# A change to a kernel

A Trainium2 kernel in raw Bass. Each change is traced through the code before it is run; then its result is given, and at the end why.

## The inputs

From the reference program:

~~~python
D_MODEL = 1024
BATCH = 1
SEQ = 512
DEPTH = 2
HEAD_DIM = 64
NSA_HEADS = 8
NSA_KV_GROUPS = 2
NSA_HPG = NSA_HEADS // NSA_KV_GROUPS
CMP_LEN = 32
CMP_STRIDE = 16
CMP_HIDDEN = 256
SEL_BLOCK = 64
SEL_TOPK = 16
WINDOW = 512
NSA_QBLOCK = 64
FORCE_BONUS = 1e4
GLA_HEADS = 4
GLA_DK = 32
GLA_DV = 64
GLA_RANK = 16
GLA_TAU = 16.0
GLA_CHUNK = 64
SG_GROUPS = 4
SG_CH = 64
SG_CHUNK = 128
NSA_W = NSA_HEADS * HEAD_DIM
GLA_W = GLA_HEADS * GLA_DV
SG_W = SG_GROUPS * SG_CH
D_MIX = NSA_W + GLA_W + SG_W
KV_W = NSA_KV_GROUPS * HEAD_DIM
IN_SIZES = (NSA_W, KV_W, KV_W, KV_W, KV_W, KV_W, KV_W, NSA_HEADS * 3,
            GLA_HEADS * GLA_DK, GLA_HEADS * GLA_DK, GLA_W, GLA_RANK, GLA_W, 2 * SG_W)
D_IN = sum(IN_SIZES)
D_FF = -(-8 * D_MODEL // (3 * 256)) * 256
ROPE_THETA = 10000.0
NORM_EPS = 1e-6
DEPTH_2 = 1
GRID_W = 64
CTX_LEN = 256
Q_BLOCK = 128
DIFF_HEADS = 4
DIFF_V_DIM = 2 * HEAD_DIM
DIFF_WIDTH = DIFF_HEADS * DIFF_V_DIM
GQA_Q_HEADS = 8
GQA_KV_HEADS = 2
def setup_inputs(seed=0):
    out = dict(first_inputs(seed))
    for name, value in second_inputs(seed + 1).items():
        if name != "x":
            out[name + "_2"] = value
    return out
def setup_inputs(seed=0):
    import zlib
    import numpy as np
    out = dict(_drawn_inputs(seed))
    spreads = {}
    factors = {'attn_norm': 4.719,
     'cmp_pos_k': 8.0,
     'cmp_pos_v': 3.573,
     'gla_b_up': 5.949,
     'gla_norm': 8.0,
     'sg_ln_g': 8.0,
     'sg_ln_b': 8.0,
     'ffn_norm': 4.953,
     'final_norm': 2.759,
     'b_mod_2': 6.382,
     'norm1_g_2': 8.0,
     'norm2_g_2': 8.0,
     'diff_lq1_2': 8.0,
     'diff_lk1_2': 8.0,
     'diff_lq2_2': 5.757,
     'diff_lk2_2': 3.771,
     'diff_subln_g_2': 8.0,
     'gqa_q_norm_g_2': 8.0,
     'gqa_k_norm_g_2': 8.0,
     'peer_wq_2': 3.835,
     'peer_subkeys_2': 3.808,
     'peer_u_2': 4.279,
     'peer_v_2': 3.805,
     'final_norm_g_2': 2.838}
    for name, (base, spread) in spreads.items():
        noise = np.random.default_rng([zlib.crc32(name.encode()), seed]).standard_normal(out[name].shape)
        drawn = base * np.exp(spread * noise) if base else spread * noise
        out[name] = __import__('jax').numpy.asarray(drawn.astype(out[name].dtype))
    for name, factor in factors.items():
        out[name] = (out[name] * factor).astype(out[name].dtype)
    return out
~~~

## The kernel

This version passes the check below. Parts that the changes do not touch are left out, as marked.

~~~python
import itertools
from contextlib import ExitStack
import numpy as np
import concourse.bass as bass
from concourse import mybir
F32 = mybir.dt.float32
F32R = mybir.dt.float32r
BF16 = mybir.dt.bfloat16
U32 = mybir.dt.uint32
ALU = mybir.AluOpType
ACT = mybir.ActivationFunctionType
AX_X = mybir.AxisListType.X
# ... lines 13 to 15 left out
S = 512
# ... lines 17 to 22 left out
NC_BLK = (S - 32) // 16 + 1
# ... lines 24 to 39 left out
def sbuf(nc, shape, dt):
    return nc.sbuf_tensor(f"sbuf{next(NAMES)}", shape, dt)
def psum(nc, shape, dt):
    return nc.psum_tensor(f"psum{next(NAMES)}", shape, dt)
class Sems:
    def __init__(self, nc, ctx):
        self.nc, self.ctx = nc, ctx
    def one(self, name, credit=0):
        handle = self.ctx.enter_context(self.nc.semaphore(f"{name}_{next(NAMES)}"))
# ... lines 49 to 152 left out
def turn_and_project(nc, C, weight, src, x, gate=None, up=None):
    with ExitStack() as ctx:
# ... lines 155 to 161 left out
        turned, highs, lows, high_done, low_done, mm_done, added = [sem.one(x) for x in (
            "turned", "highs_made", "lows_made", "high_done", "low_done", "mm_done", "added")]
# ... lines 164 to 173 left out
        def _(pe):
# ... lines 175 to 180 left out
            for m in range(KT):
                s = m % 2
                pe.wait_ge(low_done, m + 1)
                if m >= 2:
                    pe.wait_ge(added, m - 1)
# ... lines 186 to 189 left out
        def _(act):
# ... lines 191 to 200 left out
            for m in range(1, KT):
                heighten(m)
                if up is not None and m >= 3:
                    act.wait_ge(added, m - 2)
                    up.norm.scalar(act, x, m - 3)
            if up is not None:
                up.first_high(act)
                for m in range(KT - 3, KT - 1):
                    act.wait_ge(added, m + 1)
                    up.norm.scalar(act, x, m)
        @block.vector
        def _(dve):
# ... lines 213 to 222 left out
            for m in range(KT):
# ... lines 224 to 227 left out
                nc.vector.scalar_tensor_tensor(x[:, m, :], acc[:, m % 2, :], by, x[:, m, :], ALU.mult, ALU.add
                                               ).then_inc(added, 1)
# ... lines 230 to 235 left out
def down_and_modulation(nc, C, A, l, w, w_landed, w_high, w_low, x_high, x_low, x, ring, mod):
# ... lines 237 to 240 left out
    with ExitStack() as ctx:
# ... lines 242 to 245 left out
        high_done, low_done, mm_done, added = [sem.one(x) for x in ("high_done", "low_done", "mm_done", "added")]
# ... lines 247 to 268 left out
        def _(pe):
# ... lines 270 to 277 left out
            for m in range(KT):
                s = m % 2
                if m >= 2:
                    pe.wait_ge(added, m - 1)
# ... lines 282 to 297 left out
        def _(dve):
# ... lines 299 to 319 left out
            for m in range(KT):
# ... lines 321 to 325 left out
                nc.vector.tensor_tensor(x[:, m, :], acc[:, m % 2, :], x[:, m, :], ALU.add).then_inc(added, 1)
# ... lines 327 to 329 left out
class LateNorm:
    def __init__(self, nc, ctx, C, gain_src, squares, high, low):
        self.nc, self.C, self.gain_src, self.squares, self.high, self.low = nc, C, gain_src, squares, high, low
        sem = Sems(nc, ctx)
        self.gain, self.inv = [ctx.enter_context(sbuf(nc, x, F32)) for x in ([P, KT], [P, S])]
        self.gain_landed, self.highs, self.lows, self.squared, self.summed, self.total_made, self.rooted, self.inverted = [
            sem.one(x) for x in ("gain_landed", "highs_made", "lows_made", "squared", "summed", "total_made", "rooted", "inverted")]
# ... lines 337 to 371 left out
class FeedForward:
    def __init__(self, nc, ctx, weight, norm, w_high, w_low):
        assert FT % 2 == 0
        self.nc, self.weight, self.norm, self.w_high, self.w_low = nc, weight, norm, w_high, w_low
        sem = Sems(nc, ctx)
        self.w = ctx.enter_context(sbuf(nc, [P, 2, KT * P], F32))
        self.w_landed, self.high_done = sem.two("w_landed"), sem.two("high_done")
        self.low_done, self.mm_done = sem.two("low_done", 1), sem.two("mm_done", 1)
# ... lines 380 to 397 left out
    def run(self, x, prod, a_high, a_low, load_next):
# ... lines 399 to 401 left out
        with ExitStack() as ctx:
# ... lines 403 to 446 left out
                    act.wait_ge(scaled[s], p + 1)
                    nc.scalar.activation(sig[:, s, :], sig[:, s, :], ACT.Silu).then_inc(gated[s], 1)
                    split_next(1)
                norm.scalar(act, x, KT - 1)
                norm.take_root(act, prod[:, 1, :], total[:, :])
                ahead(act, self.high, gate)
            @block.vector
            def _(dve):
                def multiply(p, s, split_next):
                    split_next(0)
                    dve.wait_ge(mm_done[0], 2 * p + s + 2)
                    dve.wait_ge(product[s], p + 1)
                    nc.vector.tensor_tensor(sig[:, s, :], acc[:, 2 * s, :], inv[:, :], ALU.mult).then_inc(scaled[s], 1)
                    split_next(1)
                    dve.wait_ge(kept[s], p + 1)
                    dve.wait_ge(gated[s], p + 1)
                    nc.vector.tensor_tensor(prod[:, s, :], sig[:, s, :], inv[:, :], ALU.mult).then_inc(scaled_gate[s], 1)
                    dve.wait_ge(scaled_gate[s], p + 1)
                    dve.wait_ge(mm_done[1], 2 * p + s + 2)
                    nc.vector.tensor_tensor(prod[:, s, :], prod[:, s, :], acc[:, 2 * s + 1, :],
                                            ALU.mult).then_inc(product[s], 1)
                    dve.wait_ge(product[s], p + 2)
                    nc.vector.tensor_copy(a_high[:, 2 * p + s, :], prod[:, s, :]).then_inc(rounded, 1)
                    dve.wait_ge(rounded, 2 * p + s + 1)
                    nc.vector.tensor_tensor(a_low[:, 2 * p + s, :], prod[:, s, :], a_high[:, 2 * p + s, :].bitcast(F32),
                                            ALU.subtract).then_inc(kept[s], 1)
                norm.vector(dve, x, KT - 1)
                norm.invert(dve, prod[:, 1, :])
# ... lines 475 to 482 stand in the diff
        self.kw = [min(P, keys - j * P) for j in range(self.kt)]
        self.q0 = [j * P if kind == "causal" else 0 for j in range(self.kt)]
        if kind == "small":
            self.pieces = [("small", None)]
        elif kind == "causal":
            self.pieces = [("row", t) for t in range(ST)]
        else:
            self.pieces = [("row", 0), ("row", 1), ("tails", 0), ("row", 2), ("row", 3), ("tails", 2)]
    def blocks(self, t):
        return t + 1 if self.kind == "causal" else self.kt
def running(counts):
    return [0] + list(itertools.accumulate(counts))
class Rows:
    def __init__(self, tiles, high, low, n):
        self.tiles, self.high, self.low, self.n = tiles, high, low, n
        self.results, self.used = len(tiles), len(tiles) * KT * P
    def loads(self, w):
        return [(w[:, m * KT * P:(m + 1) * KT * P], tile[0]) for m, tile in enumerate(self.tiles)]
    def finish(self, m):
        return self.tiles[m][1]
class Cols:
    def __init__(self, weight, width, dst, high, low, n):
        self.weight, self.width, self.dst, self.high, self.low, self.n = weight, width, dst, high, low, n
        self.each = min(S // width, n // P)
        self.results, self.used = n // P // self.each, KT * width
    def loads(self, w):
        return [(w[:, 0:self.used].rearrange("p (k c) -> p k c", k=KT), self.weight.rearrange("(k p) c -> p k c", p=P))]
    def finish(self, m):
        return "plain"
class Projection:
    Z = 4
    def __init__(self, nc, ctx, C, units, tables=(None, None, None), tables_landed=None, tables_need=0):
        self.nc, self.C, self.units = nc, C, units
        self.cos, self.sin, self.rot = tables
        self.tables_landed, self.tables_need = tables_landed, tables_need
        self.w = ctx.enter_context(sbuf(nc, [P, 2, max(x.used for x in units)], F32))
        self.w_landed = Sems(nc, ctx).two("w_landed")
        self.need, loaded = [], [0, 0]
        for u, unit in enumerate(units):
            loaded[u % 2] += len(unit.loads(self.w[:, u % 2, :]))
            self.need.append(16 * loaded[u % 2])
# ... lines 524 to 526 left out
    def run(self, front=None, late=None, x=None, x_landed=None, load_ahead=None):
# ... lines 528 to 531 left out
        res0 = running([unit.results for unit in units])
        how = [units[u].finish(m) for u, m in results]
        norms, ropes = running(["norm" in x for x in how]), running(["rope" in x for x in how])
# ... lines 535 to 772 left out
                        late.add(dve, k)
                for r in range(R + 2):
                    if r < R and first(r) and results[r][0] + 1 < U and (r or late is None):
                        lower(results[r][0] + 1)
                    if late is not None and r == 1:
                        late.invert(dve, root_row[:, :])
                        dve.wait_ge(late.inverted, 1)
                    if late is not None and 1 <= r <= by_rows:
                        scale(r - 1)
                    if front is not None:
                        front.vector(dve, r, total, late)
                    if 1 <= r < R + 1 and "norm" in how[r - 1]:
                        normalise(r - 1)
                    if r >= 2 and "rope" in how[r - 2]:
                        rotate(r - 2)
def warm_up(nc, C, bank):
    for _ in range(WARM):
        nc.tensor.matmul(bank[:, :], C.ident_r[:, :], C.ident_r[:, :].unsqueeze(1).to_broadcast([P, S // P, P]),
                         start=True, stop=True)
def attention(nc, C, items, q_src, k_src, v_src, n_q, n_k, n_v, keypad, dv, out, gates=None, own_mask=None, lam=None,
              subln=None, side=None):
    N = len(items)
    wide = dv == P
    HALVES = 2 if wide else 1
    NT = ST // HALVES
    W = dv + 1
    KTM = max(x.kt for x in items)
    RING, LEAD = 3 if side else 4, 2
    piece0 = running([len(x.pieces) for x in items])
    block0 = running([x.kt for x in items])
    qs_by = running([x.first_q for x in items])
# ... lines 804 to 810 stand in the diff
        sb = lambda shape, dt=F32: ctx.enter_context(sbuf(nc, shape, dt))
        q_in, k_in = sb([P, RING, S]), sb([P, RING, keypad])
        q_twice, q_low = sb([P, n_q, S], F32R), sb([HD + 1, n_q, S], F32R)
        k_both, k_one = sb([P, n_k, keypad], F32R), sb([HD + 1, n_k, keypad], F32R)
        v = sb([P, n_v, KTM, W])
        prob = sb([P, 2, KTM, S])
        rowmax, top = sb([P, 4, 2, ST]), sb([P, 4, ST])
        minus = sb([P, 4, ST], F32R)
        floor, rden, factor = sb([P, 2, ST]), sb([P, 2, ST]), sb([P, 2, ST])
        part = sb([P, 2, NT, dv])
        if wide:
            gain, squares = sb([P, P]), sb([P, ST, P])
            ssq, root, rms = sb([P, N // 2, ST]), sb([P, N // 2, ST]), sb([P, N // 2, ST])
        scores = ctx.enter_context(psum(nc, [P, 2, S], F32))
        shifted = ctx.enter_context(psum(nc, [P, 2, S], F32))
        summed = ctx.enter_context(psum(nc, [P, 3 if wide else SUMS + 1, S], F32))
        if not wide:
            sums_sb = sb([W, SUMS, S])
        row = ctx.enter_context(psum(nc, [P, S], F32))
        q_landed, k_landed = [[sem.one(f"{n}_landed{r}") for r in range(RING)] for n in "qk"]
        v_landed = [sem.one(f"v_landed{r}") for r in range(n_v)]
        (q_high, q_lowered, k_high, k_lowered, scores_made, max_read, minus_made, row_made, row_placed, shifted_made,
         exp_read, pv_done, pv_half, ones_set, floored, inverted, factored, taken, added, top_made, gain_landed,
         squared, rooted, scaled, sums_copied, sums_turned) = [
            sem.one(x) for x in (
                "q_high", "q_lowered", "k_high", "k_lowered", "scores_made", "max_read", "minus_made", "row_made",
                "row_placed", "shifted_made", "exp_read", "pv_done", "pv_half", "ones_set", "floored", "inverted",
                "factored", "taken", "added", "top_made", "gain_landed", "squared", "rooted", "scaled", "sums_copied", "sums_turned")]
        block = ctx.enter_context(nc.Block())
        def result(i, u):
            tiles = slice(u * NT, (u + 1) * NT)
            at = (i // 2 if wide else items[i].q) * dv
            return out[:, tiles, at:at + dv]
        @block.sync
        def _(sp):
            for i in range(N):
                x = items[i]
                if x.first_k:
# ... lines 849 to 851 left out
                    for half in range(2):
                        sp.dma_start(k_in[half * HD:(half + 1) * HD, r, 0:x.pad], k_src(x.k)).then_inc(k_landed[r], 16)
                if x.first_q:
# ... lines 855 to 857 left out
                    for half in range(2):
                        sp.dma_start(q_in[half * HD:(half + 1) * HD, r, :], q_src(x.q)).then_inc(q_landed[r], 16)
                if x.first_v:
                    at = v[0:x.keys, x.v, 0, 0:dv] if x.keys < P else v[:, x.v, 0:x.kt, 0:dv]
# ... lines 862 to 864 left out
                if i == 0 and wide:
                    sp.dma_start(gain[:, :], subln.to_broadcast([P, P])).then_inc(gain_landed, 16)
        @block.tensor
        def _(pe):
            def raw(i, n):
                x = items[i]
                kind, t = x.pieces[n]
                at = piece0[i] + n
                bank = at % 2
                if n == 0:
                    pe.wait_ge(q_high, qs_by[i] + x.first_q)
                    pe.wait_ge(k_lowered, ks_by[i] + x.first_k)
# ... lines 877 to 879 left out
                if kind == "small":
                    for t in range(ST):
                        nc.tensor.matmul(scores[:, bank, t * 32:t * 32 + x.pad], qt(t), k_both[:, x.k, 0:x.pad],
                                         start=True, stop=True)
                        mm = nc.tensor.matmul(scores[:, bank, t * 32:t * 32 + x.keys], C.ident_b[:, :],
                                              own_mask[0][:, t, 0:x.keys], start=False, stop=True, skip_group_check=True)
                elif kind == "row":
                    n = (t + 1) * P if x.kind == "causal" else min(S, x.keys)
                    mm = nc.tensor.matmul(scores[:, bank, 0:n], qt(t), k_both[:, x.k, 0:n], start=True, stop=True)
                    if x.kind == "causal":
                        mm = nc.tensor.matmul(scores[:, bank, n - P:n], C.ident_b[:, :], C.mask_q[:, :],
                                              start=False, stop=True, skip_group_check=True)
                else:
                    for u in range(2):
                        w = x.keys - S
                        mm = nc.tensor.matmul(scores[:, bank, u * w:(u + 1) * w], qt(t + u), k_both[:, x.k, S:x.keys],
# ... lines 896 to 905 left out
            def shift(i, j):
                x = items[i]
                at = block0[i] + j
                if j == 0:
                    pe.wait_ge(row_placed, i + 1)
                    pe.wait_ge(q_lowered, qs_by[i] + x.first_q)
                    pe.wait_ge(k_lowered, ks_by[i] + x.first_k)
# ... lines 913 to 918 left out
                if x.kind == "causal":
                    mm = nc.tensor.matmul(shifted[:, at % 2, x.q0[j]:x.q0[j] + P], C.ident_b[:, :], C.mask_k[:, :],
                                          start=False, stop=True, skip_group_check=True)
                if x.kind == "small":
                    mm = nc.tensor.matmul(to, C.ident_b[0:x.keys, 0:x.keys], own_mask[1][0:x.keys, :],
                                          start=False, stop=True, skip_group_check=True)
                mm.then_inc(shifted_made, 1)
            def values(i, t):
                x = items[i]
                u, tt = t // NT, t % NT
                half = HALVES * i + u
                if t == 0 and x.first_v:
                    pe.wait_ge(v_landed[x.v], 16)
                if tt == 0 and half >= 3:
                    pe.wait_ge(taken, half - 2)
                pe.wait_ge(exp_read, block0[i] + x.blocks(t))
                for j in range(x.blocks(t)):
                    mm = nc.tensor.matmul(summed[:, half % 3, tt * W:(tt + 1) * W], prob[0:x.kw[j], i % 2, j, t * P:(t + 1) * P],
# ... lines 937 to 942 left out
            def sums(i, j):
                x = items[i]
                if j == 0:
                    if x.first_v:
# ... lines 947 to 963 left out
            for i in range(LEAD):
                for n in range(len(items[i].pieces)):
# ... lines 966 to 968 left out
            for i in range(N):
                x = items[i]
                ahead = [] if i + LEAD >= N else list(range(len(items[i + LEAD].pieces)))
                late = [] if i == 0 else list(range(ST if wide else items[i - 1].kt))
                for j in range(x.kt):
                    shift(i, j)
                    if j == min(1, x.kt - 1) and i + 1 < N:
# ... lines 976 to 980 left out
                    for t in late[:-(-len(late) // left)]:
                        if wide:
# ... lines 983 to 986 left out
                    if j == x.kt - 1 and not wide and i >= 2:
# ... lines 988 to 990 left out
            for t in range(ST if wide else items[-1].kt):
                if wide:
                    values(N - 1, t)
                else:
                    sums(N - 1, t)
            if not wide:
                turn_sums(N - 2)
                turn_sums(N - 1)
        @block.vector
        def _(dve):
# ... lines 1001 to 1004 left out
            def maxima(i, steps=()):
                steps = list(steps)
                x = items[i]
                if i >= 4:
                    dve.wait_ge(minus_made, i - 3)
                for n, (kind, t) in enumerate(x.pieces):
# ... lines 1011 to 1013 left out
                    if kind == "small":
                        op = nc.vector.tensor_reduce(rowmax[:, i % 4, 0, :],
                                                     scores[:, bank, 0:ST * 32].rearrange("p (t n) -> p t n", n=32)
                                                     [:, :, 0:x.keys], AX_X, ALU.max)
                    elif kind == "row":
                        n = (t + 1) * P if x.kind == "causal" else min(S, x.keys)
# ... lines 1020 to 1025 left out
                        left = len(x.pieces) - (at - piece0[i])
                        for step in steps[:len(steps) // left]:
                            side.vector(dve, step)
                        steps = steps[len(steps) // left:]
                dve.wait_ge(max_read, piece0[i + 1])
                if i >= 4:
                    dve.wait_ge(row_made, i - 3)
                if x.kind == "full":
                    nc.vector.tensor_tensor(top[:, i % 4, :], rowmax[:, i % 4, 0, :], rowmax[:, i % 4, 1, :],
                                            ALU.max).then_inc(top_made, 1)
                    dve.wait_ge(top_made, i + 1)
                    most = top[:, i % 4, :]
                else:
                    most = rowmax[:, i % 4, 0, :]
                nc.vector.tensor_scalar(minus[:, i % 4, :], most, MAX_FLOOR, -1.0, ALU.max,
                                        ALU.mult).then_inc(minus_made, 1)
            def finish(i, u):
                x = items[i]
                half = HALVES * i + u
                w = half % 2
                if not wide:
                    dve.wait_ge(sums_turned, i + 1)
                elif u == HALVES - 1:
                    dve.wait_ge(pv_done, i + 1)
                else:
                    dve.wait_ge(pv_half, i + 1)
                got = summed[:, half % 3 if wide else SUMS, 0:NT * W].rearrange("p (t d) -> p t d", d=W)
                if half >= 2:
                    dve.wait_ge(taken, half - 1)
                sums = got[:, :, dv]
                if x.kind == "small":
                    nc.vector.tensor_scalar(floor[:, w, 0:NT], sums, 1e-30, None, ALU.max).then_inc(floored, 1)
                    dve.wait_ge(floored, half + 1)
                    sums = floor[:, w, 0:NT]
                nc.vector.reciprocal(rden[:, w, 0:NT], sums).then_inc(inverted, 1)
# ... lines 1061 to 1067 stand in the diff
                elif wide and i % 2:
                    nc.vector.tensor_scalar(factor[:, w, 0:NT], rden[:, w, 0:NT], lam[:, 0:1], None,
                                            ALU.mult).then_inc(factored, 1)
                    dve.wait_ge(factored, HALVES * (i // 2) + u + 1)
                    by = factor
                to = result(i, u)
                if adds_to(i):
                    n = adds_by[i] + u
                    if n >= 2:
                        dve.wait_ge(added, n - 1)
                    to = part[:, n % 2, :, :]
                nc.vector.tensor_tensor(to, got[:, :, 0:dv], by[:, w, 0:NT].unsqueeze(2).to_broadcast([P, NT, dv]),
                                        ALU.mult).then_inc(taken, 1)
            def square(h):
                d = out[:, :, h * P:(h + 1) * P]
                dve.wait_ge(added, 2 * h + 2)
                nc.vector.tensor_tensor(squares[:, :, :], d, d, ALU.mult).then_inc(squared, 1)
                dve.wait_ge(squared, 2 * h + 1)
                nc.vector.tensor_reduce(ssq[:, h, :], squares[:, :, :], AX_X, ALU.add).then_inc(squared, 1)
            for i in range(LEAD):
                maxima(i)
            for i in range(N):
                steps = range(block0[i], block0[i + 1])
                if i + LEAD < N:
                    maxima(i + LEAD, steps)
                elif side:
                    for step in steps:
                        side.vector(dve, step)
                if wide and i:
                    for u in range(HALVES):
                        finish(i - 1, u)
                if not wide and i >= 2:
                    finish(i - 2, 0)
                if wide and i >= 3 and i % 2:
                    square((i - 3) // 2)
            if not wide:
                finish(N - 2, 0)
            for u in range(HALVES):
                finish(N - 1, u)
            if wide:
                square(N // 2 - 1)
# ... lines 1109 to 1112 left out
                for h in range(N // 2):
# ... lines 1114 to 1122 left out
        def _(act):
            def heighten(i):
                x = items[i]
                if x.first_k:
# ... lines 1127 to 1130 left out
                if x.first_q:
# ... lines 1132 to 1134 left out
            def placed(i):
                act.wait_ge(row_made, i + 1)
                nc.scalar.activation(q_low[HD:HD + 1, items[i].q, :], row[0:1, :], ACT.Copy).then_inc(row_placed, 1)
# ... lines 1138 to 1142 left out
            for i in range(min(LEAD + 1, N)):
                heighten(i)
            placed(0)
            for i in range(N):
                x = items[i]
                if side and i >= 2:
                    copy_sums(i - 2)
                for j in range(x.kt):
# ... lines 1151 to 1156 left out
                    if j == min(1, x.kt - 1) and i + 1 < N:
                        placed(i + 1)
                    if j == 0:
                        if not wide and not side and i >= 2:
                            copy_sums(i - 2)
                        if i + LEAD + 1 < N:
                            heighten(i + LEAD + 1)
                    if side:
                        side.scalar(act, block0[i] + j)
            if not wide:
                copy_sums(N - 2)
                copy_sums(N - 1)
            if wide:
                act.wait_ge(squared, N)
                nc.scalar.activation(root[:, :, :], ssq[:, :, :], ACT.Sqrt, bias=C.eps[:, 0:1],
                                     scale=1 / P).then_inc(rooted, 1)
        @block.gpsimd
        def _(pool):
            def lower(i):
                x = items[i]
                if x.first_k:
                    n, r = ks_by[i], ks_by[i] % RING
                    pool.wait_ge(k_high, n + 1)
                    nc.gpsimd.tensor_tensor(k_both[0:HD, x.k, 0:x.pad], k_in[0:HD, r, 0:x.pad],
                                            k_one[0:HD, x.k, 0:x.pad].bitcast(F32), ALU.subtract).then_inc(k_lowered, 1)
                if x.first_q:
                    n, r = qs_by[i], qs_by[i] % RING
                    pool.wait_ge(q_high, n + 1)
                    nc.gpsimd.tensor_tensor(q_low[0:HD, x.q, :], q_in[0:HD, r, :], q_twice[0:HD, x.q, :].bitcast(F32),
                                            ALU.subtract).then_inc(q_lowered, 1)
# ... lines 1187 to 1193 stand in the diff
            for i in range(min(LEAD + 1, N)):
                lower(i)
            for i in range(N):
                if i + LEAD + 1 < N:
                    lower(i + LEAD + 1)
                if side:
                    for step in range(block0[i], block0[i + 1]):
                        side.pool(pool, step)
                    if i >= LEAD and adds_to(i - LEAD):
                        add(i - LEAD, 0)
                elif adds_to(i):
                    for u in range(HALVES):
                        add(i, u)
            if side:
                for i in range(N - LEAD, N):
                    add(i, 0)
def load_and_cast(nc, moves, src_q, src_k, cmp_q, cmp_k):
    with ExitStack() as ctx:
        sem = Sems(nc, ctx)
        q, k = ctx.enter_context(sbuf(nc, [P, ST, 32], F32)), ctx.enter_context(sbuf(nc, [32, S], F32))
        landed, cast = sem.one("landed"), sem.one("cast")
        block = ctx.enter_context(nc.Block())
        @block.sync
        def _(sp):
            sp.dma_start(q[:, :, :], src_q).then_inc(landed, 16)
            sp.dma_start(k[:, :], src_k).then_inc(landed, 16)
            for (dst, src), moved in moves:
                sp.dma_start(dst, src).then_inc(moved, 16)
# ... lines 1222 to 1226 left out
class FrontWork:
    def __init__(self, nc, ctx, C, A, l, zT, w1_first, gates, rank_d, kc_d, vc_d, h_high, h_low):
        self.nc, self.C, self.A, self.l, self.zT, self.gates, self.rank_d = nc, C, A, l, zT, gates, rank_d
        self.kc_d, self.vc_d, self.h_high, self.h_low = kc_d, vc_d, h_high, h_low
        nb = NC_BLK
        sem = Sems(nc, ctx)
        sb = lambda shape, dt=F32: ctx.enter_context(sbuf(nc, shape, dt))
        self.w, self.w_high, self.w_low = sb([P, KT, 40]), sb([P, KT, 40], F32R), sb([P, KT, 40], F32R)
        self.g, self.r = sb([40, S]), sb([40, S])
        self.w1s = (w1_first, sb([P, 16, 256]))
        self.raw, self.w2s, self.poss = sb([P, 4, S]), sb([P, 2, 2, HD]), sb([P, 2, 16])
        self.blocks, self.hidt, self.hid = sb([P, 2, 16, 2 * nb]), sb([2 * nb, 2, 256]), sb([P, 4, 2 * nb])
        self.kc_cos, self.kc_sin = sb([HD, 2 * nb]), sb([HD, 2 * nb])
        self.kc, self.kcos, self.ksin = sb([HD, 2 * nb]), sb([HD, 2 * nb]), sb([HD, 2 * nb])
        self.kout, self.vc = sb([HD, 2 * nb + 1]), sb([nb, 2, HD])
        (self.small_landed, self.w1_landed, self.raw_landed, self.small_high, self.small_low, self.gates_mm, self.made,
         self.gates_turned, self.gates_taken, self.hid_mm, self.blocks_made, self.hidt_made, self.hid_turned, self.hid_made,
         self.kc_mm, self.kc_copied, self.turned, self.vc_mm, self.parts_made, self.roped, self.vc_made, self.stored) = [
            sem.one(x) for x in (
                "small_landed", "w1_landed", "raw_landed", "small_high", "small_low", "gates_mm", "made", "gates_turned",
                "gates_taken", "hid_mm", "blocks_made", "hidt_made", "hid_turned", "hid_made", "kc_mm", "kc_copied", "turned",
                "vc_mm", "parts_made", "roped", "vc_made", "stored")]
# ... lines 1249 to 1268 left out
    def last_sync(self, sp):
        nb = NC_BLK
# ... lines 1271 to 1277 left out
    def tensor(self, pe, r, banks, rot, tokens_taken):
        nc, C, nb = self.nc, self.C, NC_BLK
# ... lines 1280 to 1325 left out
    def scalar(self, act, r, banks):
        nc, nb = self.nc, NC_BLK
# ... lines 1328 to 1333 left out
        if r == 7:
            act.wait_ge(self.gates_turned, 1)
            nc.scalar.activation(self.gates[:, :, :], banks[:, 1, 0:96].rearrange("p (t c) -> p t c", t=ST),
# ... lines 1337 to 1352 left out
    def vector(self, dve, r, banks, late):
        nc, nb = self.nc, NC_BLK
# ... lines 1355 to 1380 left out
class SideBranches:
    H, DK, LEVELS = 4, 32, [1] + GLA_LEVELS
    def __init__(self, nc, ctx, C, A, l, zT, ztok, rank_d, scratch, out):
        self.nc, self.C, self.A, self.l = nc, C, A, l
        self.zT, self.ztok, self.rank_d, self.out = zT, ztok, rank_d, out
        sem = Sems(nc, ctx)
        sb = lambda shape: ctx.enter_context(sbuf(nc, shape, F32))
        self.q, self.k, self.b, self.diff, self.decay = [sb([P, S]) for _ in range(5)]
        self.qd, self.kd = sb([P, 2, self.H, S // 2]), sb([P, 2, S])
        self.rank, self.wup, self.bup, self.norm = sb([16, S]), sb([16, P]), sb([P, 1]), sb([P, HD])
        self.v, self.r = sb([P, ST, 256]), sb([P, ST, 256])
        self.near, self.mask = sb([P, ST * self.H, P]), sb([P, 8, P])
        self.osq = self.qd[:, 0, :, :].rearrange("p h s -> p (h s)")
        self.ssq, self.root, self.inv = sb([P, 16]), sb([P, 16]), sb([P, 16])
        self.mean, self.var, self.sroot, self.sinv = sb([P, ST]), sb([P, ST]), sb([P, ST]), sb([P, ST])
        self.causal, self.sbias = sb([P, P]), sb([P, 4])
        self.far = scratch[:, 0:6, :]
        self.vu = scratch[:, 0:4, :]
        self.sq = scratch[:, 4:6, :].rearrange("p a (b c) -> p (a b) c", c=256)
        self.w = scratch[:, 6, :].rearrange("p (g i) -> p g i", g=4)
        self.lng, self.lnb = scratch[:, 7, 0:256], scratch[:, 7, 256:512]
        self.bank = ctx.enter_context(psum(nc, [P, S], F32))
        self.mask_landed = sem.one("mask_landed")
        (self.zeroed, self.up_landed, self.sg_landed, self.gla_landed, self.filled, self.bank_read, self.gate_made, self.soft_made,
         self.scanned, self.diffed, self.decayed, self.factors,
         self.silu_made, self.gained, self.o_copied, self.o_squared, self.o_summed, self.o_rooted, self.o_scaled,
         self.sg_gelu, self.sg_mean, self.sg_centred, self.sg_square, self.sg_var, self.sg_rooted, self.sg_inv,
         self.sg_normed, self.sg_weights, self.side_out) = [sem.one(x) for x in (
             "zeroed", "up_landed", "sg_landed", "gla_landed", "side_filled", "side_bank_read", "gate_made", "soft_made", "scanned",
             "diffed", "decayed", "factors_made", "silu_made", "gained", "o_copied",
             "o_squared", "o_summed", "o_rooted", "o_scaled", "sg_gelu", "sg_mean", "sg_centred", "sg_square", "sg_var",
             "sg_rooted", "sg_inv", "sg_normed", "sg_weights", "side_out")]
        self.base = [3] + [8 + 6 * n for n in range(8)] + [55]
        fills = [(0, "up", 0, 0)] + [(self.base[0] + t, "level", 0, t) for t in range(ST)]
        for n in range(1, 9):
            fills += [(self.base[n] + 2 * t, "level", n, t) for t in range(2)]
        fills += [(self.base[9] + t, "level", 9, t) for t in range(4)]
        fills += [(12, "gate", 0, 0), (18, "gate", 1, 0)]
        fills += [(60 + t, "out", 0, t) for t in range(ST)]
        self.fill_at = {step: (f, what, n, t) for f, (step, what, n, t) in enumerate(sorted(fills))}
        assert len(self.fill_at) == len(fills)
        self.last_fill = {n: max(f for f, what, m, _ in self.fill_at.values() if what == "level" and m == n)
                          for n in range(len(self.LEVELS))}
        self.pairs = {8: [(0, 0, 1), (1, 2, 3)], 9: [(2, 0, 2), (3, 0, 3), (4, 1, 2), (5, 1, 3)]}
        self.pair_at = {(j, i): at for pairs in self.pairs.values() for at, j, i in pairs}
    LOADS = (2, 5, 6, 7)
    def load(self, sp, i):
# ... lines 1428 to 1433 left out
        if i == 5:
            for dst, src in ((self.vu, tokens(T_V, 512)), (self.w, A["sg_w"][l]), (self.sbias[:, :], A["sg_b"][l]),
                             (self.lng, A["sg_lng"][l].to_broadcast([P, 256])),
                             (self.lnb, A["sg_lnb"][l].to_broadcast([P, 256])), (self.causal[:, :], A["c_causal"])):
# ... lines 1438 to 1445 left out
        if step not in self.fill_at:
# ... lines 1447 to 1511 left out
        if step in self.fill_at and self.fill_at[step][1] == "out":
# ... lines 1513 to 1521 left out
        if step in self.fill_at:
# ... lines 1523 to 1616 left out
    def differences(self, dve, n):
        nc, s = self.nc, self.LEVELS[n]
        half = s // 2
# ... lines 1620 to 1626 left out
        ref = bv[:, :, half - 1:half].to_broadcast([P, S // s, half])
        nc.vector.tensor_tensor(dv[:, :, half:s], bv[:, :, half:s], ref, ALU.subtract).then_inc(self.diffed, 1)
        nc.vector.tensor_tensor(dv[:, :, 0:half], ref, bv[:, :, 0:half], ALU.subtract).then_inc(self.diffed, 1)
    def pool(self, pool, step):
# ... lines 1631 to 1636 left out
        if step == 3:
            pool.wait_ge(self.sg_landed, 96)
            nc.gpsimd.tensor_tensor(self.w, self.w, self.causal[:, :].unsqueeze(1).to_broadcast([P, 4, P]),
# ... lines 1640 to 1719 left out
class QueryPicks:
    T, Z, NEAR, KEPT = TOPK, 4, 4, 112
    def __init__(self, nc, ctx, C, A, high, low):
        self.nc, self.C, self.A, self.high, self.low = nc, C, A, high, low
        self.w = ctx.enter_context(sbuf(nc, [P, 2, 2 * KT * P], F32))
        self.w_landed = Sems(nc, ctx).two("w_landed")
# ... lines 1726 to 1729 left out
    def run(self, stream, ids, weights, iota, iota_landed):
        nc, C, A, w, T, Z, KEPT = self.nc, self.C, self.A, self.w, self.T, self.Z, self.KEPT
        with ExitStack() as ctx:
# ... lines 1733 to 1753 left out
            def _(sp):
                for h in range(PH):
                    if h >= 2:
                        sp.wait_ge(scored, h - 1)
                    for p in range(2):
                        sp.dma_start(kk[:, h % 2, p, :], A["keys"][2 * h + p]).then_inc(keys_landed[h % 2], 16)
# ... lines 1760 to 1934 left out
def peer_experts(nc, C, xT, hT, h_tok, stream, ids, weights, ut, u, v, u_in, y, x_d):
# ... lines 1936 to 1954 left out
    with ExitStack() as ctx:
# ... lines 1956 to 2040 left out
        def _(pe):
# ... lines 2042 to 2045 left out
            def gates(n):
# ... lines 2047 to 2067 left out
            def down(s):
                pe.wait_ge(w_made, s + 1)
                pe.wait_ge(v_landed[s % HELD], 16 * (s // HELD + 1))
                for t in range(ST - GT):
                    for half in range(2):
                        mm = nc.tensor.matmul(y_ps[:, 2 * t + half, :], w[:, s % 3, t * P:(t + 1) * P],
                                              v_in[:, s % HELD, half * S:(half + 1) * S], start=(s == 0), stop=(s == NKEY - 1))
                mm.then_inc(y_made, 1)
            for n in range(GROUPS):
                gates(n)
            for s in range(NKEY):
                up(s)
                if s + GROUPS < QUARTERS * GROUPS:
                    gates(s + GROUPS)
# ... lines 2082 to 2237 left out
INPUTS = dict(
# ... lines 2239 to 2246 left out
    gq_g=(P, 1), gk_g=(P, 1), wq=(2 * PH, P, D), keys=(2 * PH, P, NKEY),
    peer_ut=(NKEY, P, D), peer_u=(NKEY * NKEY, D), peer_v=(NKEY * NKEY, D),
    c_ident=(P, P), c_ones64=(P, P), c_rot=(P, P), c_rot2=(P, P), c_cos=(P, S), c_sin=(P, S), c_cos2=(P, S),
    c_sin2=(P, S), c_kcos=(HD, 2 * NC_BLK), c_ksin=(HD, 2 * NC_BLK), c_causal=(P, P), c_levels=(P, 8, P),
# ... lines 2251 to 2297 left out
def block1(nc, A, C, xT, hT, mod, keep):
# ... lines 2299 to 2302 left out
    kc_d, vc_d = dram("kc", (2, HD, NC_BLK + 1)), dram("vc", (2, NC_BLK, HD))
    gates = keep.enter_context(sbuf(nc, [P, ST, 24], F32))
# ... lines 2305 to 2307 left out
    load_and_cast(nc, [((xT[:, k, :], A["xT"][k * P:(k + 1) * P, :]), x_landed[k]) for k in range(KT)],
                  A["c_cmp_q"], A["c_cmp_k"], cmp_q, cmp_k)
    with nc.Fori(0, DEPTH) as l:
        with ExitStack() as ctx:
            heads = ctx.enter_context(sbuf(nc, [P, ST, D], F32))
            w1_first = heads[:, :, :].rearrange("p t (a c) -> p (t a) c", c=256)
            with ExitStack() as c2:
                sb = lambda shape, dt=F32: c2.enter_context(sbuf(nc, shape, dt))
                cos, sin, rot = sb([P, S]), sb([P, S]), sb([P, P])
                h_high, h_low = sb([P, KT, S], F32R), sb([P, KT, S], F32R)
                tables_landed = Sems(nc, c2).one("tables_landed")
                late = LateNorm(nc, c2, C, A["gains1"][l], hT, h_high, h_low)
                ends = [("rope", roped[at:at + P, :]) for at in (0, 128, 256, 384)]
                ends += [("plain", zT[Z_KC:Z_KC + P, :]), ("plain", zT[Z_VC:Z_VC + P, :])]
                ends += [("rope", roped[at:at + P, :]) for at in (512, 640)]
                ends += [("plain", zT[Z_GQ:Z_GQ + P, :]), ("plain", zT[Z_GK:Z_GK + P, :])]
                made = [(A["w_fm"][l][i], how, None, dst) for i, (how, dst) in enumerate(ends)]
                units = [Rows(made[i:j], h_high, h_low, S) for i, j in ((4, 5), (5, 6), (0, 2), (2, 4), (6, 8), (8, 10))]
                units += [Cols(A["w_tm"][l][:, c:c + 256], 256, ztok[:, c:c + 256], h_high, h_low, S)
                          for c in range(0, T_COLS, 256)]
                projection = Projection(nc, c2, C, units, (cos, sin, rot), tables_landed, 48)
                front = FrontWork(nc, c2, C, A, l, zT, w1_first, gates, rank_d, kc_d, vc_d, h_high, h_low)
                def load_ahead(sp):
                    late.load(sp)
                    projection.load(sp, 0)
                    projection.load(sp, 1)
                    for dst, src in ((cos, "c_cos"), (sin, "c_sin"), (rot, "c_rot")):
                        sp.dma_start(dst[:, :], A[src]).then_inc(tables_landed, 16)
                    front.load(sp)
# ... lines 2337 to 2344 stand in the diff
                return roped[krow[b] + g * HD:krow[b] + (g + 1) * HD, :] if b else kc_d[g]
            def v_src(v):
                b, g = v // 2, v % 2
                cols = slice(vcol[b] + g * HD, vcol[b] + (g + 1) * HD) if b else None
                return ztok[:, cols].rearrange("(t p) d -> p t d", p=P) if b else vc_d[g]
            attention(nc, C, items, lambda h: roped[h * HD:(h + 1) * HD, :], k_src, v_src, 8, 6, 6, S, HD, heads,
                      gates=gates, own_mask=(cmp_q, cmp_k), side=side)
            c2.close()
            down_landed = Sems(nc, ctx).one("w_down_landed")
            split = ctx.enter_context(sbuf(nc, [P, 2 * KT * S + 4 * KT * P], F32R))
            part = lambda at, *dims: split[:, at:at + dims[0] * dims[1]].rearrange("p (a b) -> p a b", a=dims[0])
            norm = LateNorm(nc, ctx, C, A["gains2"][l], hT, part(0, KT, S), part(KT * S, KT, S))
            up = FeedForward(nc, ctx, A["w_ffn"][l], norm, part(2 * KT * S, 2, KT * P),
                             part(2 * KT * S + 2 * KT * P, 2, KT * P))
            turn_and_project(nc, C, A["w_out"][l], heads, xT, up=up)
            a_high, a_low = [ctx.enter_context(sbuf(nc, [P, FT, S], F32R)) for _ in range(2)]
            free = heads[:, :, :].rearrange("p t d -> p (t d)")
            w_down, prod = free[:, 0:FT * P], free[:, FT * P:FT * P + 2 * S].rearrange("p (a s) -> p a s", a=2)
            up.run(xT, prod, a_high, a_low,
                   lambda sp: sp.dma_start(w_down, A["w_down"][l][0]).then_inc(down_landed, 16))
            down_and_modulation(nc, C, A, l, w_down, down_landed, part(0, 2, FT * P), part(2 * FT * P, 2, FT * P),
                                lambda k: a_high[:, k, :], lambda k: a_low[:, k, :], xT,
                                hT[:, :, :].rearrange("p (a k) s -> p a (k s)", a=2), mod)
        nc.all_engine_barrier()
    with ExitStack() as ctx:
        gain = ctx.enter_context(sbuf(nc, [P, KT], F32))
        rmsnorm(nc, C, xT, gain[:, :], xT, gain_src=A["gain_end"])
def block2(nc, A, C, xT, hT, mod):
    dram = lambda name, shape: nc.dram_tensor(name, shape, F32).ap()
# ... lines 2374 to 2376 left out
    with ExitStack() as ctx:
# ... lines 2378 to 2414 left out
        with ExitStack() as c2:
            mixed = c2.enter_context(sbuf(nc, [P, ST, D], F32))
            attention(nc, C, [Item(m, m, m // 2, "full", N2, True, True, m % 2 == 0) for m in range(8)],
                      lambda m: qr[m * HD:(m + 1) * HD, :], lambda m: kr[m * HD:(m + 1) * HD, :],
                      lambda v: tokens(v * P, P), 8, 8, 4, N2, P, mixed, lam=lam, subln=A["subln"])
            attention(nc, C, [Item(h, h // 4, h // 4, "full", N2, True, h % 4 == 0, h % 4 == 0) for h in range(8)],
# ... lines 2421 to 2454 left out
def constants():
# ... lines 2456 to 2460 left out
    def turned(half):
        r = np.zeros((P, P), f)
        for m in range(P):
            if m % (2 * half) < half:
                r[m + half, m] = -1
            else:
                r[m - half, m] = 1
        return r
    c["c_rot"], c["c_rot2"] = turned(32), turned(16)
    def table(pos, half):
        inv = (1.0 / (f(10000.0) ** (np.arange(half, dtype=f) / f(half)))).astype(f)
# ... lines 2472 to 2476 left out
    cos, sin = table(np.arange(NC_BLK) * 16 + 31, 32)
# ... lines 2478 to 2497 left out
def tiles(w):
    K, N = w.shape
    return np.ascontiguousarray(w.reshape(K // P, P, N // P, P).transpose(2, 1, 0, 3).reshape(N // P, P, K))
def columns(v):
    return np.ascontiguousarray(v.reshape(-1, P).T)
def laid_out(I):
# ... lines 2504 to 2514 left out
    small = cat((1280, 24), (1816, 16))
    a["w_small"] = small.reshape(DEPTH, KT, P, 40).transpose(0, 2, 1, 3)
# ... lines 2517 to 2541 left out
    a["keys"] = I["peer_subkeys_2"][0].reshape(2 * PH, NKEY, P).transpose(0, 2, 1)
# ... lines 2543 to 2546 left out
def kernel(**inputs):
# ... lines 2548 to 2550 left out
    arrays = laid_out({n: np.asarray(v) for n, v in inputs.items()})
    args = {}
    for n, shape in INPUTS.items():
        assert arrays[n].shape == tuple(shape), (n, arrays[n].shape, shape)
        args[n] = nc.dram_tensor(n, shape, F32, kind="ExternalInput").ap()
    out = nc.dram_tensor("out_x", (D, S), F32, kind="ExternalOutput").ap()
# ... lines 2557 to 2559 left out
~~~

## The check

Each version is built for the chip and then run in the instruction-level simulator with its race detector on. The run must end, and the outputs must be finite and agree with the reference within bounds. A version can fail by a data race, a semaphore race, a deadlock, NaN or inf, wrong values, a read of memory that it has not written, or a refusal by the build. The simulator fills memory that was never written with NaN and refuses most reads of bytes that still belong to an earlier tile.

## Change 1, to the kernel above

~~~diff
--- before.py
+++ after.py
@@ -475,8 +475,8 @@
                 dve.wait_ge(norm.inverted, 1)
                 ahead(dve, self.lower, multiply)
 class Item:
-    def __init__(self, q, k, v, kind, keys, first_q=False, first_k=False, first_v=False):
-        self.q, self.k, self.v, self.kind, self.keys = q, k, v, kind, keys
+    def __init__(self, q, k, v, kind, keys, first_q=False, first_k=False, first_v=False, branch=0):
+        self.q, self.k, self.v, self.kind, self.keys, self.branch = q, k, v, kind, keys, branch
         self.first_q, self.first_k, self.first_v = first_q, first_k, first_v
         self.kt = (keys + P - 1) // P
         self.pad = keys + keys % 2
@@ -804,7 +804,7 @@
     ks_by = running([x.first_k for x in items])
     SUMS = 1 if side else 2
     def adds_to(i):
-        return (gates is not None and i >= n_q) or (wide and i % 2 == 1)
+        return (gates is not None and not items[i].first_q) or (wide and i % 2 == 1)
     adds_by = running([HALVES * adds_to(i) for i in range(N)])
     with ExitStack() as ctx:
         sem = Sems(nc, ctx)
@@ -1061,7 +1061,7 @@
                 dve.wait_ge(inverted, half + 1)
                 by = rden
                 if gates is not None:
-                    nc.vector.tensor_tensor(factor[:, w, :], rden[:, w, :], gates[:, :, 3 * x.q + i // n_q],
+                    nc.vector.tensor_tensor(factor[:, w, :], rden[:, w, :], gates[:, :, 3 * x.q + x.branch],
                                             ALU.mult).then_inc(factored, 1)
                     dve.wait_ge(factored, i + 1)
                     by = factor
@@ -1187,7 +1187,9 @@
             def add(i, u):
                 n = adds_by[i] + u
                 pool.wait_ge(taken, HALVES * i + u + 1)
-                if n >= n_q:
+                if not wide and n % 2:
+                    pool.wait_ge(added, n)
+                if wide and n >= n_q:
                     pool.wait_ge(added, n - n_q + 1)
                 place = result(i, u)
                 nc.gpsimd.tensor_tensor(place, part[:, n % 2, :, :], place, ALU.add).then_inc(added, 1)
@@ -2337,8 +2339,8 @@
                 projection.run(front, late, xT, x_landed, load_ahead)
             c2 = ctx.enter_context(ExitStack())
             side = SideBranches(nc, c2, C, A, l, zT, ztok, rank_d, hT, heads)
-            items = [Item(h, 2 * b + h // 4, 2 * b + h // 4, kind, keys, b == 0, h % 4 == 0, h % 4 == 0)
-                     for b, kind, keys in ((0, "small", NC_BLK), (1, "causal", S), (2, "causal", S)) for h in range(8)]
+            items = [Item(h, 2 * b + h // 4, 2 * b + h // 4, kind, keys, b == 1, h % 4 == 0, h % 4 == 0, b)
+                     for h in range(8) for b, kind, keys in ((1, "causal", S), (0, "small", NC_BLK), (2, "causal", S))]
             krow, vcol = (None, 512, 640), (None, T_VS, T_VW)
             def k_src(k):
                 b, g = k // 2, k % 2
~~~

### Trace

1. Hunks in order.
   - `Item` gains `branch`.
   - `adds_to` goes from `i >= n_q` to `not items[i].first_q`; this feeds `adds_by`, the `part` slots and the `added` counts.
   - The gate column goes from `3 * x.q + i // n_q` to `3 * x.q + x.branch`.
   - `add` gets a wait on `added` at odd n when not wide; the older wait stays for wide only.
   - The item list is reordered from branch-major to head-major, branches 1, 0, 2. This touches the order of every ring, of `prob`, of `q_low`, of the side steps, and of `placed`.

2. New list, N = 24:
   - i=0: q0, k2, causal, kt 4, first_q.
   - i=1: q0, k0, small, kt 1.
   - i=2: q0, k4, causal, kt 4.
   - i=3: q1, k2, causal, first_q. i=4: q1, small. i=5: q1, causal.
   - Last: i=21, 22, 23 with q7 and k3, k1, k5.

   first_k is set at i=0, 1, 2 and 12, 13, 14, so all six k are loaded. first_q is set at 0, 3, ..., 21, so all eight q are loaded. block0 is 0, 4, 5, 9, 13, 14, 18, ..., 72. The old total was 8 + 64 = 72, so the number of side steps is unchanged.

3. Gate column. Before, i // 8 was b; now `x.branch` is b, passed as the last argument. For i=1, the column is 3*0+0; for i=23, 3*7+2 = 23, inside the 24 columns. The wide callers have gates None. `dve.wait_ge(factored, i + 1)` still sees one increment per item. This is sound.

4. Adds. adds_to is true at i = 1, 2, 4, 5, ..., 22, 23, giving n = 0, 1, 2, ..., 15. At i=0 `finish` writes straight to `out`, head 0. At i=1 it writes part[0], at i=2 part[1], both for head 0.
   - Pool `add(1,0)` waits `taken` 2, which needs items 0 and 1 taken, so the base value is there.
   - `add(2,0)`, n=1, waits `taken` 3 and `added` 1, so the read-modify-write of head 0 follows the first one.
   - `add(4,0)`, n=2, touches head 1 only, and waits `taken` 5.
   - For i=4, n=2, DVE waits `added` 1 before reusing part[0]; only add 0 can give the first increment, because add 1 itself waits for it. For i=5, n=3, it waits `added` 2.

   Last: n=15 waits `added` 15, and the fifteen earlier adds supply that. No cycle appears: Pool adds i-2 in its trip i, and DVE finishes i-2 in its trip i. For the wide call, `adds_to` keeps its second term, `gates is not None` is false, and `wide and n >= n_q` keeps the old wait. The second wide=False call inside block2 has gates None, so it adds nothing.

5. Side work and loads. Could Pool's step 3, now within item 0, stall for ever on `pool.wait_ge(self.sg_landed, 96)`, whose DMAs SP issues at i == 5? Pool has by then done lower(0) to lower(3). SP at i=3 loads q number 1 into ring slot 1, its first use; i=4 and i=5 load no q or k. Slots 0, 1, 2 of k_in take items 0, 1, 2. So nothing visible holds SP before i=5. The ring waits and the body of `load` are left out, so this closes only as far as printed lines show. No deadlock is visible.

6. `row` and `minus`: minus uses i % 4, unaffected by item kind. For kt=1 items `min(1, x.kt - 1)` is 0, so row(i+1) and placed(i+1) both fall at j=0. PE issues all four sums of the previous causal item there; these read prob[(i-1)%2], already exponentiated. Nothing hangs on this.

7. `q_low`. Its shape is [HD+1, n_q, S], with one slot per q, not per item. Row HD is written by ACT: `nc.scalar.activation(q_low[HD:HD + 1, items[i].q, :], row[0:1, :], ACT.Copy)` in `placed(i)`. It carries the shift of item i, the negated row maximum. `shift` waits `pe.wait_ge(row_placed, i + 1)` at j == 0 only, and then uses the row for every j up to kt-1. The matmul operands themselves are in left-out lines, but `k_one` has HD+1 rows with an `ones_set` semaphore, and the row_placed wait stands in `shift`; this row is what it protects.

8. Who separates placed(i+1) from the later shifts of item i? Before, items i and i+1 had different q, so the write went to another slot; the same slot came back eight items later. Now items 0 and 1 both have q = 0. Trace of item 0:
   - PE: shift(0,0), shift(0,1), the row for item 1 near j == 1, then shift(0,2), shift(0,3).
   - ACT: exponent of block 0, exponent of block 1, then at `j == min(1, x.kt - 1)` calls `placed(1)`, which waits only `row_made` >= 2 and writes q_low[64, 0, :]. Only after that does it take blocks 2 and 3.

9. Could a wait in shift(0,2) or shift(0,3) order them? The two `shifted` banks alternate by at % 2, so block 2 needs the exponent of block 0 and block 3 that of block 1. Both come before placed(1) on ACT. Neither makes PE follow the write, and `act.wait_ge(row_made, i + 1)` covers PE only to the row instruction, issued before the remaining shifts. Thus the ACT write and the PE reads of q_low row 64, slot 0, are unordered. The Trainium skill's architecture page states that engines run in parallel and meet only through semaphores.

10. Extent. Item 1 is small, kt 1: placed(2) comes after the exponent of its one block, so shift(1,0) is done; safe. Item 2 to item 3 changes q; safe. The clash repeats for 0→1, 3→4, ..., 21→22. If ACT wins, blocks 2 and 3 of item 0 get the compressed branch's maximum while blocks 0 and 1 had the selected branch's, which also gives wrong weights; if PE wins, values are right. The conflict does not depend on timing for a detector working from semaphores.

11. Weighing. The gate index, adds and loads close. The row of `q_low` shared by consecutive items is overwritten without order, from the first head on, in the first attention call. Wrong values are a possible consequence, behind the detector. Forecast: the race detector reports ACT's write in `placed(1)` against PE's reads in shift(0,2) or shift(0,3).

Verdict before the run: it fails with a data race (chance of passing: 4 in 100).

### Result

The version failed with a data race.

~~~text
RaceCondition: Single-core race (core 0)
WRITE(sbuf183) without proper synchronization with prior op READ(sbuf183) which is PE instruction #857, but this WRITE is only synchronized with PE instructions through #853.
Prior Instruction I-1715 :  PE Matmult out=[dt.float32@psum196_set+256:[[1024, 128], [1, 256]]] in=[dt.float32r@sbuf183_set+256:[[4096, 65], [1, 256]], dt.float32r@sbuf185_set+1280:[[3072, 65], [1, 128]]] start_tensor_calc=False stop_tensor_calc=True tile_size=(128, 128) tile_position=(0, 0) 
Current Instruction I-3579 : ACT Activation wait:S[row_made_219]>=2 out=[dt.float32r@sbuf183_set+262144:[[4096, 1], [1, 512]]] in=[dt.float32@psum199_set:[[512, 1], [1, 512]], 0, 1, 0] func=ActivationFunctionType.Copy  update:S[row_placed_220]++1
~~~

## Trying a fix

Steps 8 to 10 found the race: the message's ACT Activation with row_made>=2 is `placed(1)`, writing row 64 of q_low (sbuf183); PE #857 is shift(0,2). A separate slip: reordered small items wait `floored` at half + 1, though only small items raise it; item 1 would hang.

~~~diff
--- before.py
+++ after.py
@@ -1056,5 +1056,5 @@
                 if x.kind == "small":
                     nc.vector.tensor_scalar(floor[:, w, 0:NT], sums, 1e-30, None, ALU.max).then_inc(floored, 1)
-                    dve.wait_ge(floored, half + 1)
+                    dve.wait_ge(floored, sum(y.kind == "small" for y in items[:i + 1]))
                     sums = floor[:, w, 0:NT]
                 nc.vector.reciprocal(rden[:, w, 0:NT], sums).then_inc(inverted, 1)
@@ -1155,5 +1155,5 @@
                                          shifted[0:x.kw[j], (block0[i] + j) % 2, x.q0[j]:S],
                                          ACT.Exp, scale=HD ** -0.5).then_inc(exp_read, 1)
-                    if j == min(1, x.kt - 1) and i + 1 < N:
+                    if j == x.kt - 1 and i + 1 < N:
                         placed(i + 1)
                     if j == 0:
~~~

`placed(i + 1)` now follows the exponent of item i's last block, which likely waits for that block's shift, so no shift of item i can still read the row. PE makes the next row before that last shift, so no cycle appears. The `floored` targets become 1 to 8, matching its increments. What remains open is the left-out side work and loads, whose waits may depend on the old item order. Chance of passing: 77 in 100.

The patched version passed the check.

The pass confirms that both edits together suffice; no run tested either alone, and the patched version was not run on a chip. The later `placed(i + 1)` cures the race, given the exponent wait, which stands in left-out lines. It gives up the overlap of row placement with later blocks, in the other attention calls too, where neighbours have different queries. The forecast's "PE makes the next row before that last shift" fails for small items: with kt 1, `shift(i, j)` comes first.

## Why change 1 failed

A row kept per query may be rewritten only after the last shift that reads it. `act.wait_ge(row_made, i + 1)` does not order that. Branch-major order did, with uses of a slot eight items apart. The skill's architecture page says engines run in parallel and meet only through semaphores, so a chip could use the wrong shift.

Second rule: a wait must count what raises its semaphore. Small items once came first, so position and count agreed.

The trace in hindsight. The forecast was right. Steps 7 to 9 decided it, and the message confirms the pair of accesses that step 11 named.

Step 5's "No deadlock is visible" holds for the side loads that it weighs, but not for the version. Step 3 checked the `factored` count and passed over `floored`, and step 11's list of what closes omits it too. The race comes first, since DVE reaches `finish(1, 0)` only in its trip 3. No run showed the hang, because the first try mended both places at once; it follows from the count in the printed lines.

The words "already exponentiated" in step 6, the order of exponents and the bank waits in steps 8 and 9, the operands in step 7 and the ring waits in step 5 rested on left-out lines. Step 4's "has gates None" for the second block2 call was a guess. The result settles the operands, and the pass shows that the side work and loads do not hang in the new item order.

To carry over. When a work list is reordered, check every buffer indexed by a field of the item for uses of one slot that now stand closer together. Also recount each semaphore that only some kinds of item increment but whose wait uses the item's position.
